# A change to a kernel

A Trainium2 kernel in raw Bass. Each change is traced through the code before it is run; then its result is given, and at the end why.

## The inputs

From the reference program:

~~~python
D_MODEL = 1024
BATCH = 1
SEQ = 512
DEPTH = 2
EPS = 1e-6
HEAD_DIM = 64
Q_BLOCK = 128
LRU_WIDTH = 512
LRU_BLOCKS = 8
LRU_BLOCK = LRU_WIDTH // LRU_BLOCKS
CONV_WIDTH = 4
LRU_C = 8.0
NSA_HEADS = 8
NSA_KV_GROUPS = 2
NSA_HPG = NSA_HEADS // NSA_KV_GROUPS
CMP_LEN = 32
CMP_STRIDE = 16
CMP_HIDDEN = 128
SLC_LEN = 64
SLC_TOPN = 8
WIN = 512
FORCE_SCORE = 1e4
DSA_HEADS = 16
DSA_KV_HEADS = 2
DSA_HPG = DSA_HEADS // DSA_KV_HEADS
IDX_HEADS = 8
IDX_DIM = 64
IDX_TOPK_MAX = 256
D_FF = -(-8 * D_MODEL // (3 * 256)) * 256
NSA_Q = NSA_HEADS * HEAD_DIM
NSA_KV = NSA_KV_GROUPS * HEAD_DIM
IN0_SIZES = (LRU_WIDTH, LRU_WIDTH, NSA_Q, NSA_KV, NSA_KV, NSA_KV, NSA_KV, NSA_KV, NSA_KV, NSA_HEADS * 3)
IN0 = sum(IN0_SIZES)
MIX0 = LRU_WIDTH + NSA_Q
IN1_SIZES = (DSA_HEADS * HEAD_DIM, DSA_KV_HEADS * HEAD_DIM, DSA_KV_HEADS * HEAD_DIM, IDX_HEADS * IDX_DIM, IDX_DIM, IDX_HEADS)
IN1 = sum(IN1_SIZES)
MIX1 = DSA_HEADS * HEAD_DIM
A_WIDTH = D_MODEL // 2
CHUNK = 128
BLOCK = 128
def setup_inputs(seed=0):
    out = dict(first_inputs(seed))
    for name, value in second_inputs(seed + 1).items():
        if name != "x":
            out[name + "_2"] = value
    return out
def setup_inputs(seed=0):
    import zlib
    import numpy as np
    out = dict(_drawn_inputs(seed))
    spreads = {}
    factors = {'l0_norm_mix': 3.32,
     'l0_norm_ffn': 2.95,
     'l0_mod_b': 2.993,
     'l0_conv_b': 4.936,
     'l0_lru_ba': 8.0,
     'l0_lru_bx': 8.0,
     'l0_cmp_pe_k': 7.447,
     'l0_cmp_w1_k': 2.783,
     'l0_cmp_w2_k': 2.684,
     'l1_norm_mix': 3.877,
     'l1_norm_ffn': 2.92,
     'l1_mod_b': 4.042,
     'even_norm_g_2': 3.423,
     'even_b_in_2': 3.221,
     'even_v_ln_g_2': 8.0,
     'even_v_ln_b_2': 8.0,
     'even_b_s_2': 6.364,
     'even_conv_b_2': 3.26,
     'even_conv_ln_g_2': 16.002,
     'even_conv_ln_b_2': 16.433,
     'odd_norm_g_2': 8.0,
     'ffn_norm_g_2': 3.054,
     'ffn_conv_b_2': 3.133,
     'final_norm_g_2': 8.092}
    for name, (base, spread) in spreads.items():
        noise = np.random.default_rng([zlib.crc32(name.encode()), seed]).standard_normal(out[name].shape)
        drawn = base * np.exp(spread * noise) if base else spread * noise
        out[name] = jnp.asarray(drawn.astype(out[name].dtype))
    for name, factor in factors.items():
        out[name] = (out[name] * factor).astype(out[name].dtype)
    return out
~~~

## The kernel

This version passes the check below. Parts that the changes do not touch are left out, as marked.

~~~python
from contextlib import ExitStack
import numpy as np
import concourse.bass as bass
from concourse import mybir
F32 = mybir.dt.float32
F32R = mybir.dt.float32r
ALU = mybir.AluOpType
ACT = mybir.ActivationFunctionType
AX_X = mybir.AxisListType.X
P = 128
D = 1024
T = 512
KB = D // P
QB = T // P
HD = 64
SCALE = HD ** -0.5
# ... lines 17 to 24 left out
CMP_LEN, CMP_STRIDE, NCMP = 32, 16, (T - 32) // 16 + 1
# ... lines 26 to 31 left out
HIGHEST = 3e38
# ... lines 33 to 77 left out
PROB_STEPS = 4
SCORES_AHEAD = 3
# ... lines 80 to 92 left out
def build(nc, A):
    with ExitStack() as ctx:
        base = (nc.sbuf_base + 63) // 64 * 64
        place = [base]
        def sb(name, shape, dt=F32, at=None):
            size = int(np.prod(shape[1:])) * 4
# ... lines 99 to 104 left out
        bank = [ctx.enter_context(nc.psum_tensor(f"bank{n}", [P, 512], F32)) for n in range(8)]
        FIRST_BANK = [bank[7], bank[4], bank[3], bank[7]]
        CHAIN = bank[6]
# ... lines 108 to 129 left out
        mask = sb("mask", [P, QB, T])
        blocks = sb("blocks", [P, 2, CMP_STRIDE, 64], at=mask_at)
        cmask = sb("cmask", [P, QB, 32])
        stat = sb("stat", [P, 3, 64])
# ... lines 134 to 138 left out
        small = sb("small", [P, QB, 24])
# ... lines 140 to 167 left out
        prob = s("prob", [P, PROB_STEPS, 2, T], 0)
        probT = s("probT", [P, 4, T], 16)
# ... lines 170 to 172 left out
        vdiag = g("vdiag", [P, 4, HD], 24.25)
# ... lines 174 to 189 left out
        cpT = v("cpT", [P, 2, QB, P], 12)
# ... lines 191 to 264 left out
        score_ready = sem("score_ready")
        masked_ready = sem("masked_ready")
        exp_ready = sem("exp_ready")
        pt_done = sem("pt_done")
        pt_even = sem("pt_even")
        pt_odd = sem("pt_odd")
        pv_done = sem("pv_done")
        factor_ready = sem("factor_ready")
        weights_ready = sem("weights_ready")
        ot_hi = sem("ot_hi")
        ot_lo = sem("ot_lo")
# ... lines 276 to 334 left out
        def taps_beside(p):
            start = 1 + sum(n for q, n in TAPS_WITH.items() if q < p)
            return range(start, start + TAPS_WITH.get(p, 0))
        def diag(k):
            return diag16[:, k, :] if k < 16 else diag_rest[:, k - 16, :]
        TAP_BANK = (7, None, 6, 5)
# ... lines 341 to 350 left out
        ADD_AT = [SQ_AT[r] - KB * (r > 0) - sum(q < r for q in LAST_BY_PE) for r in range(12)]
        FOLDED = (5, 7, 8, 9)
        first, second = (h_hi, h_lo), (g_hi, g_lo)
        FOLD_IN = {5: first, 7: second, 8: second, 9: first}
        UP_FROM = (first, first, second, first)
        DOWN_FROM = (second, second, first, second)
        OUT_IN = (first, first, second)
# ... lines 358 to 366 left out
                return modv[:, at:at + 1]
            return zero
        def out_gate(layer, ffn, n):
            if layer < 2:
# ... lines 371 to 433 stand in the diff
            own = SCORE_BANKS[run]
            fixed = max(EARLY[run], 1)
            return bank[4 + b] if n < fixed else bank[own[(2 * (n - fixed) + b) % len(own)]]
        @block.sync
        def _(sp_):
# ... lines 439 to 459 left out
            for p in range(P_FFN0):
                load_raw(p + RING, after=p + 1)
                m = PAIR_AT.get(p, 0)
# ... lines 463 to 481 left out
        def _(pool):
# ... lines 483 to 486 left out
            def split_from(p0, n):
                if n >= RING:
                    with pool.Fori(0, n // RING) as it:
                        for j in range(RING):
                            split_lo(it * RING + (p0 + j), (p0 + j) % RING)
# ... lines 492 to 508 stand in the diff
                pool.tensor_tensor(h_lo[:, of, :], ya[:, of, :], h_hi[:, of, :].bitcast(F32), ALU.subtract).then_inc(y_lo, 1)
            for n in range(KB // 2):
                pool.wait_ge(squares_ready, 2 * n + 2)
                pool.tensor_tensor(sq0[:, 2 * n, :], sq0[:, 2 * n, :], sq0[:, 2 * n + 1, :], ALU.add).then_inc(two_added, 1)
# ... lines 513 to 517 left out
            for p in range(P_Q1, P_OUT1):
                split_lo(p + RING, (p + RING) % RING)
                for n in (2 * (p - P_Q1), 2 * (p - P_Q1) + 1):
                    if n < 2 * len(INDEX) - IDX_HEADS:
# ... lines 522 to 525 left out
                        pool.tensor_tensor(score, irel[:, n % 4, 0:P * (i + 1)],
                                           mask[:, i, 0:P * (i + 1)] if hh == 0 else score, ALU.add).then_inc(idx_pool_added, 1)
# ... lines 528 to 546 left out
        def _(pe):
# ... lines 548 to 630 left out
            def spread(r, to, at):
                pe.wait_ge(inverse_ready, r + 1)
                for j in range(QB):
                    m = pe.matmul(to[:, P * j:P * j + P], root[:, at + j:at + j + 1].broadcast_to((P, P)), ident[:, :],
# ... lines 635 to 639 left out
            def column_sums_twice():
                pe.wait_ge(acc_ready, 5)
                for w, of in enumerate((acc, acc2)):
                    for j in range(QB):
                        m = pe.matmul(bank[4][:, QB * w + j:QB * w + j + 1], of[:, P * j:P * j + P], ones[:, 0:1],
                                      start=True, stop=True)
                m.then_inc(sums_ready, 2)
            def ffn(layer, p0, r):
                f, p = FC * layer, p0
                up, down = UP_FROM[layer], DOWN_FROM[layer]
                for n, size in enumerate(PARTS):
# ... lines 651 to 661 left out
                    panels(p + begun, 2 * size - begun, *up)
                    p += 2 * size
                    if layer == 1 and n == len(PARTS) - 1:
                        panels(p, KB, *down, size, moving=(f_lo_ready, f))
                    else:
                        two_first(p, *down, size, f)
                        panels(p + 2, KB - 2, *down, size)
# ... lines 669 to 713 stand in the diff
                    if ks[0] == 0:
                        pe.wait_ge(lo_ready, p + 1)
                        pe.wait_ge(bank_free, p - RING + 1)
                    for k in ks:
                        if k >= FIRST_OUT[run]:
                            pe.wait_ge(ot_lo, out_landed(run, k))
                        m = three(bank[slot][:, :], w_hi[:, slot, P * k:P * k + P], w_lo[:, slot, P * k:P * k + P],
                                  m_hi[:, k, :], m_lo[:, k, :], k == 0, k == KB - 1)
                    if ks[-1] == KB - 1:
                        m.then_inc(panel_done, 1)
                if last_panels is not None:
# ... lines 725 to 737 stand in the diff
                    out_part(p, range(KB - 1))
                for p in (p_out, p_out + 1):
                    out_part(p, range(KB - 1, KB))
            pe.wait_ge(csil_ready, 1)
# ... lines 742 to 755 left out
            def lru_gates(c):
                pe.wait_ge(conv_ready, c + 1)
                pe.wait_ge(lru_landed, 16)
                for w in range(2):
                    for b in range(2):
                        m = pe.matmul(bank[4 + w][HD * b:HD * b + HD, :], lruw[HD * b:HD * b + HD, w, c, :],
                                      xc[HD * b:HD * b + HD, c, :], start=True, stop=True)
# ... lines 763 to 977 left out
        def _(act):
            def split_hi(p, slot=None, landed=None):
# ... lines 980 to 986 left out
                act.activation(w_hi[:, slot, :], raw[:, slot, :], ACT.Copy).then_inc(hi_ready, 1)
            def split_hi_loop(it, p):
                split_hi(it * 4 + p, p % RING, it * 16 + 16 * (p // RING + 1))
            def square(r, n, src, scale=1.0):
                if n >= 2:
                    act.wait_ge(squares_added, ADD_AT[r] + n - 1)
                act.activation(sq[:, n % 2, :], src, ACT.Square, scale=scale).then_inc(squares_ready, 1)
            def take_root(r, width=D):
                of = bank[4][:, 0:QB]
                if r in LAST_BY_PE:
                    act.wait_ge(eight_ready, LAST_BY_PE.index(r) + 1)
                    of = root[:, 3 * QB:4 * QB]
                else:
                    act.wait_ge(sums_ready, r + 1)
                act.activation(root[:, 0:QB], of, ACT.Sqrt, bias=EPS, scale=1.0 / width).then_inc(root_ready, 1)
            def h_high(r):
                for k in range(KB):
# ... lines 1004 to 1006 left out
                    act.activation(h_hi[:, k, :], tn[:, k % 2, :], ACT.Identity, bias=shift(r, k)).then_inc(h_hi_ready, 1)
# ... lines 1008 to 1014 left out
            def project_folded(p0, r):
                for n in range(KB):
                    act.wait_ge(bank_free, p0 + n + 1)
                    act.activation(FOLD_IN[r][0][:, n, :], x[:, n, :], ACT.Copy, scale=gain(r, n)).then_inc(h_hi_ready, 1)
# ... lines 1019 to 1024 left out
            def ffn(layer, p0, r):
                f, p = FC * layer, p0
                for part, size in enumerate(PARTS):
                    with act.Fori(0, size // 2) as it:
                        for a in range(2):
# ... lines 1030 to 1039 left out
                            act.activation(DOWN_FROM[layer][0][:, it * 2 + a, :], prod[:, a, :], ACT.Copy).then_inc(f_hi_ready, 1)
                            split_hi_loop(it, p + 2 * a + 1 + RING)
                    p += 2 * size
                    f += size
                    if part < len(PARTS) - 1:
                        with act.Fori(0, KB // 4) as it:
                            for j in range(4):
                                split_hi_loop(it, p + j + RING)
                    elif layer in (0, 3):
                        project(p, r + 1)
                    else:
# ... lines 1051 to 1097 stand in the diff
            act.wait_ge(filled, 2)
            act.activation(sp[:, 1, :], sp[:, 0, :], ACT.Exp, scale=-1.0).then_inc(spexp, 1)
            act.wait_ge(x_landed, 16)
            for n in range(KB):
# ... lines 1102 to 1105 left out
            for j in range(QB):
                m = act.activation(root[:, j:j + 1], bank[j][:, 0:1], ACT.Sqrt, bias=EPS, scale=1.0 / D)
# ... lines 1108 to 1119 left out
            def copy_out(p):
# ... lines 1121 to 1129 left out
                act.activation(out, bank[p % RING][:, :], ACT.Copy).then_inc(bank_free, 1)
# ... lines 1131 to 1134 left out
            def lru_sigmoids(c):
                act.wait_ge(lgate_done, c + 1)
                act.activation(rt[:, c, 0:T], bank[4][:, :], ACT.Sigmoid, bias=col("ba", c)).then_inc(lsig_ready, 1)
                act.activation(inp[:, c, :], bank[5][:, :], ACT.Sigmoid, bias=col("bx", c)).then_inc(lsig_ready, 1)
            def lru_decays(cs):
                for c in cs:
# ... lines 1141 to 1143 left out
                    act.activation(decay[:, c % 2, :], rt[:, c, 0:T], ACT.Exp, scale=sp[:, 2, c:c + 1]).then_inc(ldecay_ready, 1)
                for c in cs:
                    act.wait_ge(ldecay_ready, c + 1)
                    act.activation(rt[:, c, 0:T], rt[:, c, 0:T], ACT.Tanh, scale=sp[:, 5, c:c + 1]).then_inc(ltanh_ready, 1)
# ... lines 1148 to 1150 left out
            for p in range(P_OUT0):
                if p == 2:
                    act.wait_ge(small_landed, 16)
                    act.activation(wg_hi[:, :, :], w_small[:, :, :], ACT.Copy).then_inc(gate_split, 1)
# ... lines 1155 to 1161 left out
                elif p == 7:
                    hidden_gelu(1)
                    act.dma_start(mask[:, :, :], A["causal"]).then_inc(masks_landed, 16)
# ... lines 1165 to 1168 left out
                elif p == 12:
                    act.wait_ge(cmax_ready, 1)
                    act.activation(cprob[:, :, :, :], cprob[:, :, :, :], ACT.Exp, scale=SCALE).then_inc(cexp_ready, 1)
# ... lines 1172 to 1199 left out
            def index_relu(n):
                i, hh = INDEX[n // 2][0], n % IDX_HEADS
                row = irel[:, n % 4, 0:P * (i + 1)]
# ... lines 1203 to 1207 left out
                act.activation(row, bank[4 + n % 4][:, 0:P * (i + 1)], ACT.Relu, scale=IDX_SCALE).then_inc(relu_ready, 1)
                if n >= IDX_HEADS:
                    act.drain()
                    act.activation(row, row, ACT.Copy, scale=small[:, i, hh:hh + 1]).then_inc(idx_scaled, 1)
            for n in range(IDX_HEADS):
                index_relu(n)
            for p in range(P_Q1, P_OUT1):
                act.wait_ge(panel_done, p + 1)
                act.activation(q1[:, p - P_Q1, :] if p < P_K1 else k1[:, :], bank[p % RING][:, :], ACT.Copy).then_inc(bank_free, 1)
# ... lines 1217 to 1233 left out
            act.activation(rb4[:, :], bank[5][:, :], ACT.Copy).then_inc(rb4_ready, 1)
# ... lines 1235 to 1242 left out
            for c in range(4):
# ... lines 1244 to 1250 left out
                act.activation(sg[:, c % 2, :], bank[p % RING][:, :], ACT.Sigmoid, bias=col("bgg", c)).then_inc(sg_ready, 1)
# ... lines 1252 to 1264 left out
            act.activation(lnst[:, :, 8:9], lnst[:, :, 7:8], ACT.Sqrt, bias=EPS).then_inc(vstd_ready, 1)
            act.wait_ge(pe_taps_done, 1)
            act.activation(cout[:, 3, :], bank[PE_TAP_BANK][:, :], ACT.Copy).then_inc(chunk3_ready, 1)
# ... lines 1268 to 1271 left out
            for c in range(4):
                act.wait_ge(bank_free, P_U + c + 1)
                act.activation(u2[:, c, :], u2[:, c, :], ACT.Gelu_apprx_tanh, bias=col("bu", c)).then_inc(u_ready, 1)
            for c in range(4):
                act.wait_ge(y_ready, LC + c + 1)
                act.activation(h_hi[:, c, :], ysp[:, c % 2, :], ACT.Copy).then_inc(y_hi, 1)
# ... lines 1278 to 1284 left out
            for c in range(4):
                act.wait_ge(cn_ready, c + 1)
                act.activation(h_hi[:, 4 + c, :], ysp[:, c % 2, :], ACT.Silu, bias=col("clnb", c))
                act.activation(ysp[:, c % 2, :], ysp[:, c % 2, :], ACT.Silu, bias=col("clnb", c)).then_inc(y_hi, 1)
            project_folded(P_OUT2, 7)
            act.dma_start(rope[:, :, :], A["rope"]).then_inc(rope_landed, 16)
            act.dma_start(mask[:, :, :], A["dilated"]).then_inc(masks_landed, 16)
            take_root(7)
            ffn(2, P_FFN2, 7)
            for p in range(P_Q3, P_V3):
# ... lines 1295 to 1300 left out
                for half in range(4):
                    of = half ^ 1
# ... lines 1303 to 1323 left out
        def _(dve):
            MUL, ADD, SUB = ALU.mult, ALU.add, ALU.subtract
# ... lines 1326 to 1332 left out
            def copy_tokens(p, out, at, times=None):
                panel_ready(p + 1)
                for half in range(2):
                    to = out[:, 2 * half:2 * half + 2, at:at + 2 * P]
                    if times is None:
                        dve.tensor_copy(to, tokens_of(p, half)).then_inc(bank_free, 1)
# ... lines 1339 to 1342 left out
            def add_square(r, n, into=None):
# ... lines 1344 to 1347 left out
                else:
                    dve.drain()
                    dve.tensor_tensor(into[:, :], into[:, :], sq[:, n % 2, :], ADD).then_inc(squares_added, 1)
# ... lines 1351 to 1353 left out
            def invert_root(r):
                dve.wait_ge(root_ready, r + 1)
                dve.reciprocal(root[:, QB:2 * QB], root[:, 0:QB]).then_inc(inverse_ready, 1)
# ... lines 1357 to 1368 left out
            def rstd_twice():
                dve.wait_ge(root_ready, 5)
                once, ratio, both = (root[:, QB * w:QB * w + QB] for w in (1, 2, 5))
                dve.reciprocal(once, root[:, 0:QB]).then_inc(inverse_ready, 1)
# ... lines 1373 to 1379 left out
                dve.tensor_tensor(both, root[:, 4 * QB:5 * QB], once, MUL).then_inc(inverse_ready, 1)
                dve.wait_ge(rstd_ready, 6)
            def norm_h(r, after_rstd=None):
# ... lines 1383 to 1386 left out
                def low(k):
                    dve.wait_ge(h_hi_ready, at + k + 1)
                    dve.scalar_tensor_tensor(out=h_lo[:, k, :], in0=tn[:, k % 2, :], scalar=shift(r, k),
                                             in1=h_hi[:, k, :].bitcast(F32), op0=ADD, op1=SUB).then_inc(h_lo_ready, 1)
# ... lines 1391 to 1400 left out
            def add_x(p, n, scale_by):
                panel_ready(p)
                dve.scalar_tensor_tensor(out=x[:, n, :], in0=bank[p % RING][:, :], scalar=scale_by, in1=x[:, n, :],
                                         op0=MUL, op1=ADD).then_inc(bank_free, 1)
# ... lines 1405 to 1414 left out
            def project_folded(layer, p0, r, is_ffn=False):
                to_hi, to_lo = FOLD_IN[r]
                dve.drain()
                def behind(n):
                    dve.wait_ge(h_hi_ready, KB * H_OF[r] + n + 1)
                    dve.drain()
                    dve.scalar_tensor_tensor(out=to_lo[:, n, :], in0=x[:, n, :], scalar=gain(r, n),
                                             in1=to_hi[:, n, :].bitcast(F32), op0=MUL, op1=SUB).then_inc(h_lo_ready, 1)
# ... lines 1423 to 1452 left out
            def ffn(layer, p0, r):
                f, p = FC * layer, p0
                to_hi, to_lo = DOWN_FROM[layer]
# ... lines 1456 to 1459 left out
                for part, size in enumerate(PARTS):
                    dve.drain()
                    with dve.Fori(0, size // 2) as it:
                        for a in range(2):
# ... lines 1464 to 1482 left out
                            dve.tensor_tensor(to_lo[:, it * 2 + a, :], prod[:, a, :], to_hi[:, it * 2 + a, :].bitcast(F32), SUB)\
# ... lines 1484 to 1488 left out
                    p += 2 * size
                    f += size
                    if part < len(PARTS) - 1:
                        for n in range(KB):
                            sum_mods(p + n + AHEAD)
                            add_x(p + n, n, out_gate(layer, True, n))
                    elif layer in (0, 3):
                        project(layer, p, r + 1, True)
                    else:
# ... lines 1498 to 1540 stand in the diff
                        copy_odd(n - SCORES_AHEAD)
                    if n >= early:
# ... lines 1543 to 1562 stand in the diff
                own = COLS[("g0mix", "g0ffn", "g1mix", "g1ffn")[r]]
                dve.scalar_tensor_tensor(out=gains[:, KB * r:KB * r + KB], in0=modv[:, at:at + KB], scalar=1.0,
                                         in1=cols[:, own:own + KB], op0=ADD, op1=MUL)
                dve.drain()
            def weighted(blocks_, n, to, used, between=None):
                w = blocks_.rearrange("p n (k m) -> p n k m", m=P)
                part = CHAIN[:, 0:n * P].rearrange("p (n m) -> p n m", m=P)
                dve.tensor_scalar(part, w[:, :, 0, :], csil[:, 0:1], None, MUL)
                for k in range(1, KB):
# ... lines 1572 to 1576 left out
                    m = dve.scalar_tensor_tensor(out=part if k < KB - 1 else to, in0=w[:, :, k, :], scalar=csil[:, k:k + 1],
                                                 in1=part, op0=MUL, op1=ADD)
# ... lines 1579 to 1583 left out
            def sum_pair(m, landed):
                for w in range(2):
                    dve.wait_ge(mod_landed[w], landed)
                    dve.scalar_tensor_tensor(out=modraw[:, w, :], in0=modraw[:, w, :], scalar=1.0, in1=crow[:, :],
                                             op0=MUL, op1=MUL, accum_out=modacc[:, w:w + 1]).then_inc(mod_summed, 1)
                dve.drain()
                at = COLS["modb"] + MOD_FIRST
                to, bias = (of.rearrange("p (n w) -> p n w", w=2)[:, m, :]
                            for of in (modv[:, MOD_FIRST:2 * MOD], cols[:, at:at + 2 * MOD - MOD_FIRST]))
                dve.tensor_tensor(to, modacc[:, :], bias, ADD)
# ... lines 1594 to 1636 left out
            def first_h(n):
                dve.wait_ge(mod_used, n + 1)
                dve.tensor_tensor(by_part(modv[:, 0:2 * KB], n), FIRST_BANK[n][:, 0:4].rearrange("p (w k) -> p w k", w=2),
                                  by_part(cols[:, COLS["modb"]:COLS["modb"] + 2 * KB], n), ADD).then_inc(first_added, 1)
# ... lines 1641 to 1651 left out
                for k in (2 * n, 2 * n + 1):
                    dve.wait_ge(h_hi_ready, k + 1)
                    dve.scalar_tensor_tensor(out=h_lo[:, k, :], in0=tn[:, k % 2, :], scalar=shift(0, k),
                                             in1=h_hi[:, k, :].bitcast(F32), op0=ADD, op1=SUB).then_inc(h_lo_ready, 1)
# ... lines 1656 to 1675 left out
            def lru_scan(c):
# ... lines 1677 to 1687 left out
                dve.tensor_tensor_scan(xc[:, c, :], a, inp[:, c, :], 0.0, MUL, ADD).then_inc(scanned, 1)
# ... lines 1689 to 1692 left out
            def lay_blocks(kv):
                dve.wait_ge(panel_done, kv + 1)
                for gr in range(2):
                    rows_ = slice(HD * gr, HD * gr + HD)
                    runs = bank[kv][rows_, :].rearrange("p (n l) -> p l n", l=CMP_STRIDE)
                    for run in range(2):
                        to = slice(HD * run, HD * run + HD)
# ... lines 1700 to 1703 left out
            top, total, factor, gated = (cst[:, w, :, :] for w in range(4))
# ... lines 1705 to 1722 left out
            def compressed_max():
# ... lines 1724 to 1736 left out
                dve.tensor_tensor(heads, heads, per_head(top), SUB).then_inc(cmax_ready, 1)
# ... lines 1738 to 1756 left out
            for p in range(P_OUT0):
# ... lines 1758 to 1763 left out
                elif p == 2:
                    dve.wait_ge(gate_split, 1)
                    dve.tensor_tensor(wg_lo[:, :, :], w_small[:, :, :], wg_hi[:, :, :].bitcast(F32), SUB).then_inc(gate_split, 1)
# ... lines 1767 to 1810 left out
            for half in range(2):
                both = tokens_of(P_V1, half)
                dve.tensor_copy(small[:, 2 * half:2 * half + 2, 0:IDX_HEADS], both[:, :, P:P + IDX_HEADS])
                dve.tensor_copy(v1t[:, 2 * half:2 * half + 2, :], both[:, :, 0:P]).then_inc(bank_free, 1)
# ... lines 1815 to 1856 left out
            def conv_taps(n, chunks):
                for _n in range(n):
# ... lines 1859 to 1867 left out
                    part = cout[:, 1, :] if c == 1 else bank[TAP_BANK[c]][:, :]
# ... lines 1869 to 2038 left out
def ffn_panels(wg, wu, wd):
    g, u, out, at = panel_arrays(wg), panel_arrays(wu), [], 0
    for size in PARTS:
        both = np.stack([g[at:at + size], u[at:at + size]], axis=1).reshape(2 * size, P, KB * P)
# ... lines 2043 to 2045 left out
def laid_out(a):
# ... lines 2047 to 2049 left out
    parts = [panel_arrays(w[:, n[k]:n[k] + P]) for k in ("kc", "vc")]
# ... lines 2051 to 2121 left out
    ends = np.arange(NCMP) * CMP_STRIDE + CMP_LEN - 1
# ... lines 2123 to 2125 left out
    half = HD // 2
# ... lines 2127 to 2144 left out
~~~

## The check

Each version is built for the chip and then run in the instruction-level simulator with its race detector on. The run must end, and the outputs must be finite and agree with the reference within bounds. A version can fail by a data race, a semaphore race, a deadlock, NaN or inf, wrong values, a read of memory that it has not written, or a refusal by the build. The simulator fills memory that was never written with NaN and refuses most reads of bytes that still belong to an earlier tile. The race detector takes semaphore waits and drains, with what follows from them, as order. Queue order serves between TensorE's matmuls and transposes, except in the row-tile case below; on another engine it does not order a compute instruction's write after an earlier compute instruction's read, whatever the distance. It also counts as data races, when nothing orders them, two engines on one PSUM bank and 32-partition quadrant, reads included; two matmuls from different row tiles of one tiling mode into one bank and quadrant; and two Pool instructions in which different Q7 cores both read or both write the same 16 partitions, the cores being counted from each operand's start partition. A wait on an engine's compute instruction covers its earlier compute instructions. Most reads of SBUF or PSUM bytes last written under another tensor's name are refused, padding included.

## Change 1, to the kernel above

~~~diff
--- before.py
+++ after.py
@@ -371,63 +371,102 @@
                 at = layer * MOD + (5 if ffn else 2) * KB + n
                 return modv[:, at:at + 1]
             return one
-        TURNS = ((QB - 1, 0), (QB - 2, 1))
-        PAIRS0 = [(i, c, br) for both in TURNS for c in range(4) for br in (1, 2) for i in both]
-        PAIRS1 = [(i, c, 0) for both in TURNS for c in range(KB) for i in both]
-        N_PAIR = len(PAIRS1)
-        assert len(PAIRS0) == N_PAIR
+        def widest(of):
+            return ((3,) + of,)
+        def ends(of):
+            return (2,) + of, (0,) + of
+        def middles(of, then):
+            return (1,) + of, (1,) + then
+        def five(of, then):
+            return [widest(of), ends(of), middles(of, then), ends(then), widest(then)]
+        UNITS0 = [u for c in range(4) for u in five((c, 1), (c, 2))]
+        UNITS1 = [u for c in range(0, KB, 2) for u in (widest((c, 0)), widest((c + 1, 0)), ends((c, 0)), ends((c + 1, 0)))]
+        UNITS1 += [middles((c, 0), (c + 1, 0)) for c in range(0, KB, 2)]
+        UNITS2 = [u for c in range(0, KB, 2) for u in five((c, 0), (c + 1, 0))]
+        UNITS = (UNITS0, UNITS1, UNITS2)
+        N_UNIT = len(UNITS0)
+        N_STEP = 4 * KB
+        assert all(len(units) == N_UNIT and sum(map(len, units)) == N_STEP for units in UNITS)
+        STEP_AT = [[sum(map(len, units[:n])) for n in range(N_UNIT + 1)] for units in UNITS]
+        def steps_of(run, n):
+            out, off = [], 0
+            for step, (i, c, br) in enumerate(UNITS[run][n], STEP_AT[run][n]):
+                out.append((step, off, i, c, br))
+                off += P * (i + 1)
+            assert off == T
+            return out
+        def masked_count(run, n, w, b):
+            at, size = STEP_AT[run][n], len(UNITS[run][n])
+            return 2 * (N_STEP * run + at) + b * size + w + 1
+        def stat_at(run, step, b):
+            return (2 * step + b) % 64
         def rows_of(b):
             return slice(HD * b, HD * b + HD)
-        def q_of(run, pair, b):
-            i, c, _ = pair
+        def q_of(run, i, c, b):
             return (q0, q1, q3)[run][rows_of(b), c, P * i:P * i + P]
-        def k_of(run, pair, b):
-            i, c, br = pair
+        def k_of(run, i, c, br, b):
             n = P * (i + 1)
             if run == 0:
                 return (ksT, kwT)[br - 1][rows_of(b), 0:n]
             return k1[rows_of(b), 0:n] if run == 1 else k3[rows_of(b), c, 0:n]
-        def place_of(pair, b):
-            c = pair[1]
-            return 2 * c + b
-        def v_of(run, pair, b, j):
-            _, c, br = pair
+        def v_of(run, c, br, b, j):
             if run == 0:
                 return vtok0[:, j, P * (br - 1) + HD * b:P * (br - 1) + HD * b + HD]
             if run == 1:
                 return v1t[:, j, HD * b:HD * b + HD]
-            at = HD * place_of(pair, b)
+            at = HD * (2 * c + b)
             return v3t[:, j, at:at + HD]
         EARLY = (1, 0, 2)
         INDEX = [(i, c) for i in reversed(range(1, QB)) for c in range(IDX_HEADS // 2)]
         FIRST_INDEX = IDX_HEADS // 2
-        GROUP = (4, 2, 2)
-        GROUPS = [N_PAIR // size for size in GROUP]
-        OT_AT = [sum(GROUPS[:run]) for run in range(3)]
         FIRST_OUT = (4, 0, 0)
-        def group_of(run, n):
-            return n // GROUP[run]
-        def group_ended(run, n):
-            return n >= 0 and n % GROUP[run] == GROUP[run] - 1
-        def blocks_of(run, n, of):
-            i = PAIRS1[n][0]
-            both = sorted(TURNS[0] if i in TURNS[0] else TURNS[1])
-            assert both[0] == min(PAIRS0[n][0], PAIRS0[n ^ 1][0])
-            return of[:, both[0]:both[1] + 1:both[1] - both[0], :]
-        def place_in_group(run, n):
-            i = (PAIRS0, PAIRS1, PAIRS1)[run][n][0]
-            return P * (1 if i >= QB // 2 else 0)
-        def group_bank(run, n):
-            return bank[4 + group_of(run, n) % 2]
-        def row_of(n, b, w):
-            return prob[:, PROB_SLOT[n % PROB_STEPS], b, 0:w]
-        def out_block(run, n, of):
-            k = FIRST_OUT[run] + (PAIRS0, PAIRS1, PAIRS1)[run][n][1]
-            return blocks_of(run, n, of[:, k, :].rearrange("p (i t) -> p i t", i=QB))
+        def out_bank(run, i, c):
+            if run == 1 and i == 1:
+                return bank[4 + c // 2 % 2]
+            return bank[4 + c % 2]
+        def out_column(run, i, c):
+            return P * (c % 2) if run == 1 and i == 1 else P * i
+        ENDED = ({4 + 5 * c: (c,) for c in range(4)},
+                 {},
+                 {5 * m + n: (2 * m + w,) for m in range(KB // 2) for w, n in enumerate((2, 4))})
+        for _c in range(0, KB, 2):
+            ENDED[1][2 * _c + 2] = ((_c, 0), (_c, 2))
+            ENDED[1][2 * _c + 3] = ((_c + 1, 0), (_c + 1, 2))
+            ENDED[1][2 * KB + _c // 2] = ((_c, 1),)
+        OT_AT = [sum(len(parts) for of in ENDED[:run] for parts in of.values()) for run in range(3)]
+        BANK_FREE = ({5 * c: c - 1 for c in range(2, 4)}, {}, {})
+        for _c in range(2, KB):
+            BANK_FREE[1][2 * (_c // 2 * 2) + _c % 2] = 2 * (_c - 1)
+            BANK_FREE[2][5 * (_c // 2) + 2 * (_c % 2)] = _c - 1
+        for _m in range(KB // 2):
+            BANK_FREE[1][2 * KB + _m] = 2 * KB - 2 + _m
+        def ended(run, n):
+            return ENDED[run].get(n, ()) if n >= 0 else ()
+        def events_until(run, n):
+            return OT_AT[run] + sum(len(parts) for at, parts in ENDED[run].items() if at <= n)
+        def out_part_of(run, part, of):
+            if run != 1:
+                return of[:, FIRST_OUT[run] + part, :]
+            c, i = part
+            if i == 1:
+                return of[:, c:c + 2, P:2 * P]
+            return of[:, c, P * i:P * i + (2 * P if i == 2 else P)]
+        def bank_part_of(run, part):
+            if run != 1:
+                return bank[4 + part % 2][:, :]
+            c, i = part
+            if i == 1:
+                return out_bank(1, 1, c)[:, 0:2 * P].rearrange("p (c t) -> p c t", c=2)
+            return out_bank(1, i, c)[:, P * i:P * i + (2 * P if i == 2 else P)]
+        def row_of(n, b, off, w):
+            return prob[:, PROB_SLOT[n % PROB_STEPS], b, off:off + w]
         def out_landed(run, k):
-            return OT_AT[run] + GROUPS[run] // 2 + k - FIRST_OUT[run] + 1
+            c = k - FIRST_OUT[run]
+            last = max(n for n in ENDED[run] if any(part == c or run == 1 and part in ((c, 1), (c - 1, 1)) and part[0] // 2 == c // 2
+                                                    for part in ENDED[run][n]))
+            return events_until(run, last)
         def odd_by_scalar(run, n):
-            return run == 0 and n % 2 == 0 or run == 1 and n < N_PAIR // 2
+            return run == 0 and n % 4 == 0 or run == 1 and n < N_UNIT // 2
         SCORE_BANKS = ((0, 1, 6, 7), (0, 1, 6, 7), (6, 7, 0, 1))
         PROB_SLOT = (0, 2, 3, 1)
         def score_bank(run, n, b):
@@ -492,17 +531,19 @@
                 for p in range(p0 + n // RING * RING, p0 + n):
                     split_lo(p, p % RING)
             def weights(run, n):
-                at = N_PAIR * run + n
-                w, u = P * ((PAIRS0, PAIRS1, PAIRS1)[run][n][0] + 1), 2 * at % 64
-                both = prob[:, PROB_SLOT[n % PROB_STEPS], :, 0:w]
-                pool.wait_ge(factor_ready, at + 1)
-                pool.tensor_tensor(both, both, stat[:, 2, u:u + 2].rearrange("p (b o) -> p b o", o=1)
-                                   .broadcast_to((P, 2, w)), ALU.mult).then_inc(weights_ready, 1)
+                steps = steps_of(run, n)
+                pool.wait_ge(factor_ready, N_UNIT * run + n + 1)
+                for step, off, i, _, _ in steps:
+                    w, u = P * (i + 1), stat_at(run, step, 0)
+                    both = prob[:, PROB_SLOT[n % PROB_STEPS], :, off:off + w]
+                    m = pool.tensor_tensor(both, both, stat[:, 2, u:u + 2].rearrange("p (b o) -> p b o", o=1)
+                                           .broadcast_to((P, 2, w)), ALU.mult)
+                m.then_inc(weights_ready, 1)
             def attention(run):
-                for n in range(EARLY[run], N_PAIR):
+                for n in range(EARLY[run], N_UNIT):
                     weights(run, n)
-                    if run == 0 and n in (8, 9, 10, 11):
-                        recurrence_low(n - 8)
+                    if run == 0 and n in (6, 7, 8, 9):
+                        recurrence_low(n - 6)
             def recurrence_low(c):
                 pool.wait_ge(y_hi, c + 1)
                 of = (2, 3, 0, 1)[c]
@@ -669,45 +710,47 @@
                     p += KB
                     f += size
             def attention(run, p_out, last_panels=None):
-                pairs_, at = (PAIRS0, PAIRS1, PAIRS1)[run], N_PAIR * run
+                at = N_UNIT * run
                 def scores(n):
                     if run == 0 and n == 0:
                         pe.wait_ge(bank_free, P_VS)
                         pe.wait_ge(cpt_copied, 2)
                     if 0 < n < EARLY[run]:
-                        pe.wait_ge(masked_ready, 2 * at + 2 * n)
+                        pe.wait_ge(masked_ready, masked_count(run, n, 0, 0) - 1)
                     elif n > max(EARLY[run], 1):
-                        pe.wait_ge(masked_ready, 2 * (at + n) + 2 - len(SCORE_BANKS[run]))
-                    w = P * (pairs_[n][0] + 1)
-                    for b in range(2):
-                        pe.matmul(score_bank(run, n, b)[:, 0:w], q_of(run, pairs_[n], b), k_of(run, pairs_[n], b),
-                                  start=True, stop=True).then_inc(score_ready, 1)
+                        pe.wait_ge(masked_ready, masked_count(run, n - 1, 0, 0) - 1)
+                    for w, (_, off, i, c, br) in enumerate(steps_of(run, n)):
+                        for b in range(2):
+                            m = pe.matmul(score_bank(run, n, b)[:, off:off + P * (i + 1)], q_of(run, i, c, b),
+                                          k_of(run, i, c, br, b), start=True, stop=True)
+                            if w == len(UNITS[run][n]) - 1:
+                                m.then_inc(score_ready, 1)
                 def turn(n):
                     pe.wait_ge(weights_ready, at + n + 1)
                     for b, copied in enumerate((pt_even, pt_odd)):
                         if n:
                             pe.wait_ge(copied, at + n)
-                        for j in range(pairs_[n][0] + 1):
+                        for j in range(QB):
                             m = pe.transpose(bank[2 + b][:, P * j:P * j + P],
                                              prob[:, PROB_SLOT[n % PROB_STEPS], b, P * j:P * j + P], ident[:, :])
                         m.then_inc(pt_done, 1)
                 def values(n):
-                    g, out, at_col = group_of(run, n), group_bank(run, n), place_in_group(run, n)
-                    if n % GROUP[run] == 0 and g >= 2:
-                        pe.wait_ge(ot_lo, OT_AT[run] + g - 1)
-                    i, c, br = pairs_[n]
-                    if run == 0 and n % GROUP[run] == 0:
+                    if n in BANK_FREE[run]:
+                        pe.wait_ge(ot_lo, events_until(run, BANK_FREE[run][n]) if run == 1 else OT_AT[run] + BANK_FREE[run][n])
+                    if run == 0 and n % 5 == 0:
+                        c = n // 5
                         for b in range(2):
-                            pe.matmul(out[rows_of(b), 0:2 * P].rearrange("p (i t) -> p i t", i=2),
-                                      vdiag[:, 2 * (c % 2) + b, :], blocks_of(run, n, cpT[:, c // 2, :, :]),
-                                      start=True, stop=False)
+                            pe.matmul(out_bank(0, 0, c)[rows_of(b), :].rearrange("p (i t) -> p i t", i=QB),
+                                      vdiag[:, 2 * (c % 2) + b, :], cpT[:, c // 2, :, :], start=True, stop=False)
                     pe.wait_ge(pt_even, at + n + 1)
                     pe.wait_ge(pt_odd, at + n + 1)
-                    for j in range(i + 1):
-                        for b in range(2):
-                            m = pe.matmul(out[rows_of(b), at_col:at_col + P], v_of(run, pairs_[n], b, j),
-                                          probT[:, 2 * (n % 2) + b, P * j:P * j + P], start=(run > 0 and j == 0),
-                                          stop=(j == i and (run > 0 or group_ended(run, n))))
+                    for _, off, i, c, br in steps_of(run, n):
+                        out, to = out_bank(run, i, c), out_column(run, i, c)
+                        for j in range(i + 1):
+                            for b in range(2):
+                                m = pe.matmul(out[rows_of(b), to:to + P], v_of(run, c, br, b, j),
+                                              probT[:, 2 * (n % 2) + b, off + P * j:off + P * j + P],
+                                              start=(run > 0 and j == 0), stop=(j == i and (run > 0 or n % 5 == 4)))
                     m.then_inc(pv_done, 1)
                 def out_part(p, ks):
                     slot, (m_hi, m_lo) = p % RING, OUT_IN[run]
@@ -725,13 +768,13 @@
                     last_panels(lambda j: scores(j // 2) if j in range(0, 2 * EARLY[run], 2) else None)
                 for n in range(EARLY[run], SCORES_AHEAD):
                     scores(n)
-                for n in range(N_PAIR):
-                    if n + SCORES_AHEAD < N_PAIR:
+                for n in range(N_UNIT):
+                    if n + SCORES_AHEAD < N_UNIT:
                         scores(n + SCORES_AHEAD)
                     turn(n)
                     if n:
                         values(n - 1)
-                values(N_PAIR - 1)
+                values(N_UNIT - 1)
                 if run == 0:
                     pe.wait_ge(y_lo, LC)
                 for p in (p_out, p_out + 1):
@@ -1051,47 +1094,43 @@
                         project_folded(p, 5 if layer == 1 else 8)
                     p += KB
             def exponentials(run, n):
-                w = P * ((PAIRS0, PAIRS1, PAIRS1)[run][n][0] + 1)
                 for b in range(2):
-                    u = 2 * (N_PAIR * run + n) + b
-                    row = row_of(n, b, w)
-                    act.wait_ge(masked_ready, u + 1)
-                    act.activation(row, row, ACT.Exp, bias=stat[:, 0, u % 64:u % 64 + 1], scale=-1.0,
-                                   accum_out=stat[:, 1, u % 64:u % 64 + 1]).then_inc(exp_ready, 1)
+                    for w, (step, off, i, _, _) in enumerate(steps_of(run, n)):
+                        u, row = stat_at(run, step, b), row_of(n, b, off, P * (i + 1))
+                        act.wait_ge(masked_ready, masked_count(run, n, w, b))
+                        act.activation(row, row, ACT.Exp, bias=stat[:, 0, u:u + 1], scale=-1.0,
+                                       accum_out=stat[:, 1, u:u + 1]).then_inc(exp_ready, 1)
             def attention(run):
-                pairs_, at = (PAIRS0, PAIRS1, PAIRS1)[run], N_PAIR * run
+                at = N_UNIT * run
                 def copy_even(n):
                     act.wait_ge(pt_done, 2 * (at + n) + 1)
                     if n >= 2:
                         act.wait_ge(pv_done, at + n - 1)
-                    w = P * (pairs_[n][0] + 1)
-                    act.activation(probT[:, 2 * (n % 2), 0:w], bank[2][:, 0:w], ACT.Copy).then_inc(pt_even, 1)
+                    act.activation(probT[:, 2 * (n % 2), :], bank[2][:, :], ACT.Copy).then_inc(pt_even, 1)
                     if odd_by_scalar(run, n):
                         act.wait_ge(pt_done, 2 * (at + n) + 2)
-                        act.activation(probT[:, 2 * (n % 2) + 1, 0:w], bank[3][:, 0:w], ACT.Copy).then_inc(pt_odd, 1)
+                        act.activation(probT[:, 2 * (n % 2) + 1, :], bank[3][:, :], ACT.Copy).then_inc(pt_odd, 1)
                 def recurrence_high(c):
                     act.wait_ge(y_ready, c + 1)
                     of = (2, 3, 0, 1)[c]
                     act.activation(h_hi[:, of, :], ya[:, of, :], ACT.Copy).then_inc(y_hi, 1)
                 def out_high(n):
-                    act.wait_ge(pv_done, at + n + 1)
-                    act.activation(out_block(run, n, OUT_IN[run][0]),
-                                   group_bank(run, n)[:, 0:2 * P].rearrange("p (i t) -> p i t", i=2), ACT.Copy)\
-                        .then_inc(ot_hi, 1)
-                for n in range(N_PAIR):
+                    for part in ended(run, n):
+                        act.wait_ge(pv_done, at + n + 1)
+                        act.activation(out_part_of(run, part, OUT_IN[run][0]), bank_part_of(run, part), ACT.Copy)\
+                            .then_inc(ot_hi, 1)
+                for n in range(N_UNIT):
                     if n >= SCORES_AHEAD:
                         copy_even(n - SCORES_AHEAD)
                     if n >= EARLY[run]:
                         exponentials(run, n)
-                    if run == 0 and n in (5, 6, 7, 8):
-                        recurrence_high(n - 5)
-                    if group_ended(run, n - SCORES_AHEAD - 1):
-                        out_high(n - SCORES_AHEAD - 1)
-                for n in range(N_PAIR - SCORES_AHEAD, N_PAIR):
+                    if run == 0 and n in (4, 5, 6, 7):
+                        recurrence_high(n - 4)
+                    out_high(n - SCORES_AHEAD - 1)
+                for n in range(N_UNIT - SCORES_AHEAD, N_UNIT):
                     copy_even(n)
-                    if group_ended(run, n - 1):
-                        out_high(n - 1)
-                out_high(N_PAIR - 1)
+                    out_high(n - 1)
+                out_high(N_UNIT - 1)
             act.dma_start(ident[:, :], A["ident"]).then_inc(consts_landed, 16)
             act.wait_ge(consts_landed, 32)
             act.activation(csil[:, :], cols[:, COLS["c"]:COLS["c"] + KB], ACT.Silu).then_inc(csil_ready, 1)
@@ -1498,43 +1537,42 @@
                         project_folded(layer, p, 5 if layer == 1 else 8, True)
                     p += KB
             def masked(run, n, b):
-                i, u = (PAIRS0, PAIRS1, PAIRS1)[run][n][0], 2 * (N_PAIR * run + n) + b
-                w = P * (i + 1)
-                dve.wait_ge(score_ready, u + 1)
+                dve.wait_ge(score_ready, 2 * (N_UNIT * run + n) + b + 1)
                 if n >= PROB_STEPS:
-                    dve.wait_ge(pt_done, u - b - 2 * PROB_STEPS + 2)
-                dve.tensor_tensor_reduce(row_of(n, b, w), score_bank(run, n, b)[:, 0:w], mask[:, i, 0:w],
-                                         -SCALE, HIGHEST, ADD, ALU.min, stat[:, 0, u % 64:u % 64 + 1])\
-                    .then_inc(masked_ready, 1)
+                    dve.wait_ge(pt_done, 2 * (N_UNIT * run + n - PROB_STEPS) + 2)
+                for step, off, i, _, _ in steps_of(run, n):
+                    w, u = P * (i + 1), stat_at(run, step, b)
+                    dve.tensor_tensor_reduce(row_of(n, b, off, w), score_bank(run, n, b)[:, off:off + w], mask[:, i, 0:w],
+                                             -SCALE, HIGHEST, ADD, ALU.min, stat[:, 0, u:u + 1])\
+                        .then_inc(masked_ready, 1)
             def invert(run, n):
-                at = N_PAIR * run + n
-                u = 2 * at % 64
-                dve.wait_ge(exp_ready, 2 * at + 2)
-                factor = stat[:, 2, u:u + 2]
-                m = dve.reciprocal(factor, stat[:, 1, u:u + 2])
+                steps = steps_of(run, n)
+                u = stat_at(run, steps[0][0], 0)
+                dve.wait_ge(exp_ready, masked_count(run, n, len(steps) - 1, 1))
+                m = dve.reciprocal(stat[:, 2, u:u + 2 * len(steps)], stat[:, 1, u:u + 2 * len(steps)])
                 if run == 0:
-                    i, c, br = PAIRS0[n]
-                    gate = small[:, i, :].rearrange("p (b c n) -> p c n b", b=2, n=3)[:, c, br, :]
                     dve.drain()
-                    m = dve.tensor_tensor(factor, factor, gate, MUL)
+                    for step, _, i, c, br in steps:
+                        u = stat_at(run, step, 0)
+                        gate = small[:, i, :].rearrange("p (b c n) -> p c n b", b=2, n=3)[:, c, br, :]
+                        m = dve.tensor_tensor(stat[:, 2, u:u + 2], stat[:, 2, u:u + 2], gate, MUL)
                 m.then_inc(factor_ready, 1)
             def attention(run, beside=None, times=0):
-                pairs_, at = (PAIRS0, PAIRS1, PAIRS1)[run], N_PAIR * run
-                half = N_PAIR // 2 - 1
+                at = N_UNIT * run
+                until = 2 * KB - 2
                 def copy_odd(n):
                     dve.wait_ge(pt_done, 2 * (at + n) + 2)
                     if n >= 2:
                         dve.wait_ge(pv_done, at + n - 1)
-                    w = P * (pairs_[n][0] + 1)
-                    dve.tensor_copy(probT[:, 2 * (n % 2) + 1, 0:w], bank[3][:, 0:w]).then_inc(pt_odd, 1)
+                    dve.tensor_copy(probT[:, 2 * (n % 2) + 1, :], bank[3][:, :]).then_inc(pt_odd, 1)
                 def out_low(n):
-                    dve.wait_ge(ot_hi, OT_AT[run] + group_of(run, n) + 1)
                     to_hi, to_lo = OUT_IN[run]
-                    dve.tensor_tensor(out_block(run, n, to_lo),
-                                      group_bank(run, n)[:, 0:2 * P].rearrange("p (i t) -> p i t", i=2),
-                                      out_block(run, n, to_hi).bitcast(F32), SUB).then_inc(ot_lo, 1)
+                    for w, part in enumerate(ended(run, n)):
+                        dve.wait_ge(ot_hi, events_until(run, n - 1) + w + 1)
+                        dve.tensor_tensor(out_part_of(run, part, to_lo), bank_part_of(run, part),
+                                          out_part_of(run, part, to_hi).bitcast(F32), SUB).then_inc(ot_lo, 1)
                 early = EARLY[run]
-                for n in range(N_PAIR):
+                for n in range(N_UNIT):
                     if n >= early:
                         masked(run, n, 0)
                     if n >= SCORES_AHEAD and not odd_by_scalar(run, n - SCORES_AHEAD):
@@ -1543,20 +1581,19 @@
                         masked(run, n, 1)
                     if n > early:
                         invert(run, n - 1)
-                    if group_ended(run, n - SCORES_AHEAD - 2):
-                        out_low(n - SCORES_AHEAD - 2)
+                    out_low(n - SCORES_AHEAD - 2)
                     if run == 0 and n in (0, 1):
                         recurrence_gated(n)
-                    if run == 1 and n < half:
-                        for _ in range((n + 1) * times // half - n * times // half):
+                    if run == 1 and n < until:
+                        for _ in range((n + 1) * times // until - n * times // until):
                             beside()
-                invert(run, N_PAIR - 1)
-                for n in range(N_PAIR - SCORES_AHEAD, N_PAIR):
+                invert(run, N_UNIT - 1)
+                for n in range(N_UNIT - SCORES_AHEAD, N_UNIT):
                     if not odd_by_scalar(run, n):
                         copy_odd(n)
-                    if group_ended(run, n - 2):
-                        out_low(n - 2)
-                out_low(N_PAIR - 1)
+                    out_low(n - 2)
+                out_low(N_UNIT - 2)
+                out_low(N_UNIT - 1)
                 dve.drain()
             def set_gains(r):
                 at = (r // 2) * MOD + (1 if r % 2 == 0 else 4) * KB
~~~

### Trace

1. The diff, in order.
- Tables: pairs (16 per run at QB=4, KB=8) become 20 units per run whose blocks fill 512 columns; new `STEP_AT`, `masked_count`, `stat_at`, `ENDED`, `BANK_FREE`, output-part helpers; `OT_AT` is recomputed.
- Pool `weights`: one multiply per step, one `weights_ready` per unit; `recurrence_low` moves to n 6..9.
- PE `scores`, `turn`, `values`: banks 0,1,6,7 for scores, 2/3 transposes, 4/5 outputs.
- ACT `exponentials`, `copy_even`, `out_high`; `recurrence_high` at n 4..7.
- DVE `masked`, `invert`, `copy_odd`, `out_low`, `beside` pacing.

2. Sizes. `five` holds 1+2+2+2+1 = 8 steps; widths are 4, 3+1, 2+2, 1+3, 4 blocks, each 512 columns. `UNITS0` is 4·5 = 20 units and 32 steps. `UNITS1` is 4·4+4 = 20 units with 4·6+4·2 = 32 steps. `UNITS2` is 20 and 32. The asserts hold. A class-free comprehension in a function sees `widest`, so the names resolve. `ends` was a table function name; a later `ends = np.arange(...)` stands in another function.

3. Stat slots. `stat_at` is (2·step+b)%64, over 32 steps exactly 0..63 per run. Across runs, a slot repeats one run later. `invert` takes `u:u+2*len(steps)`, last step 31 gives 62:64, in range. Within a unit, step slots are contiguous. Reuse of stat[:,0] in the next run: DVE writes after ACT's Exp read of the previous run; `invert` waited on every `exp_ready`. stat[:,1] written by ACT after DVE's reciprocal read: ACT's `masked_ready` wait in the next run covers earlier DVE instructions. stat[:,2] written by DVE after Pool's read: DVE's `pt_done` wait covers it, since PE waited `weights_ready`.

4. `masked_count`: DVE issues, per unit, b=0 steps then b=1 steps, each one increment. Unit at 1 with run 0, size 2, at=1: base 2; w=0,b=0 gives 3; w=1,b=1 gives 2+2+1+1 = 6. Next unit starts at base 6. Correct. ACT's `exp_ready` runs in the same b-major order, so `masked_count(..., len-1, 1)` is also the right exponent count: unit 0 gives 2, two increments. Does each `masked` wait order the Exp after its own stat write? Yes, it is on that instruction's own increment.

5. Score banks. Run 0: `fixed` = max(1,1) = 1, so n=0 uses bank 4/5; n=1 uses own[0],own[1]; n=2 own[2],own[3]; n=3 banks 0,1 again. Reuse at n must follow `masked(n-2, b=1)`. PE waits `masked_count(run, n-1, 0, 0) - 1`, the base of unit n-1, that is, all of unit n-2. For n=3: base of unit 2 is 2·3 = 6, all of units 0,1. Good. Run 2: fixed=2, own (6,7,0,1); n=2 has banks 6,7, n=3 0,1, n=4 6,7 with wait n>2. n=3 waits unit 1 done (banks 4+b early), harmless; n=2 issues after earlier code. For 0<n<EARLY, n=1 of run 2 waits all of unit 0 before rewriting banks 4/5. Run 1: EARLY 0, fixed 1; as run 0, with n=0 in banks 4/5, whose earlier releases sit outside the diff but the same position is used as before.

6. Are the two matmuls of one unit across row tiles a conflict? b=0 uses partitions 0..63, row tile 0, into one bank; b=1 uses rows 64..127 into another bank. All steps of b go to bank b, so a bank sees one row tile. Closed. `start=True` on the second step clears bits over the bank, not data, by the Trainium skill's PSUM page; each block is one matmul, so no sum is lost.

7. Score increment: only the last step increments, for b=0 then b=1. `masked(b=0)` waits 2·unit+1; the increment is on the last step's b=0 matmul, and earlier PE matmuls of the same bank are covered. But the b=0 wait passes while b=1's last matmul runs into another bank; no clash.

8. First outputs in bank 4/5 versus score bank 4/5 at n=0. `values(0)` writes bank 4 after `pt_even`/`pt_odd` of unit 0, except the run 0 `cpT` matmul, issued before those waits. `values(0)` is called after `turn(1)`, which waits `weights_ready` 2 and hence unit 0's masking. Closed.

9. Accumulation in run 0. Bank 4+c%2 gets `cpT` with `start=True` at n%5==0 over all 512 columns in rows of b (two quadrants each), then 5 units with `start=False`. Blocks: i=3 and others each for br 1 and 2: `five((c,1),(c,2))` gives (3,1); (2,1),(0,1); (1,1),(1,2); (2,2),(0,2); (3,2). Each i appears in both branches. The operand is `vdiag` K=128 against V with K=128; both full row tiles. `cpT[:, c//2]` is [P,QB,P]: 512 columns. Closed.

10. Accumulation in runs 1 and 2: `start` at j==0 for each block. Block i=2 finishes all j before block i=0 starts, so one group is open per bank×quadrant; b halves are different quadrants. In `middles` of run 1, i=1 for c and c+1 go to the same bank `4 + c//2%2`, columns 0 and 128, sequentially. In run 2 `middles((c,0),(c+1,0))` writes different banks. Closed.

11. `probT` offsets: weights of a step with width (i+1)P at `off`, transposed blocks at `off+P*j`. `turn` moves all four blocks, which the unit fills. Middle unit: off 0 and 256, i=1. `v_of` for run 0 takes its step's br. Correct.

12. Events. `ENDED[0]` is {4,9,14,19}; `ENDED[1]`: _c=0 gives units 2,3,16; _c=2 gives 6,7,17; _c=4 gives 10,11,18; _c=6 gives 14,15,19. In `UNITS1` order for c=0: widest c=0 at unit 0, widest c=1 at 1, ends at 2, 3. Parts (c,0) [block 0] and (c,2) [blocks 2,3]: block 3 came from unit 0. Good: 8·2+4 = 20 events. `ENDED[2]`: m: 5m+2 → 2m, 5m+4 → 2m+1. Unit 5m is (3,c), 5m+1 (2,c),(0,c), 5m+2 (1,c),(1,c+1): head c complete. Good. `OT_AT` = 0, 4, 24; run 2 adds 8.

13. `BANK_FREE`. Run 0: {10:1, 15:2}, wait `ot_lo` ≥ 1 and 2. Head 2 in bank 4 follows head 0 = event 1; head 3 follows head 1 = event 2. Good. Run 2: _c=2 → key 5, value 1; _c=3 → key 7, value 2. Head 2 begins at unit 5 in bank 4, needing head 0's event 1. Head 3 first writes bank 5 at unit 5·1+2 = 7 (its middle), needing event 2. Head 1 in run 2 starts at unit 2, fresh.

14. Run 1 `BANK_FREE`: _c=2 → key 4, value 2; _c=3 → key 5, value 4; ... _c=7 → key 13, value 12; then key 16+m, value 14+m. Waits `events_until(1, value)`: key 4 waits events to unit 2 = 4+2, which frees bank 4 of c=0. Key 5 to unit 4 = events of units 2,3 = 8; counts at 4 include unit 3. Good. Key 16 waits until 14: head 6 in bank 4. Key 17 (c=2, bank 5): until 15, head 7. Key 18 (bank 4): until 16. Key 19 until 17. All match.

15. Could these waits deadlock? Key 16: event of unit 14 by DVE `out_low(n-5)`: for unit 14 at DVE n=19. PE reaches `values(16)` at loop n=17, after `scores` of 19 were clipped: at n=16 it issues scores(19). ACT's `out_high(14)` is at n=18; DVE at n=19 first does `masked(19,0)`, needing scores(19), issued at PE n=16. `copy_odd(16)` at DVE n=19 needs turn(16) (PE n=16) and pv_done for unit 14 (at+15), `values(14)` at PE n=15. `invert(18)` needs Exp(18). `out_low(14)` then runs. ACT n=19 `copy_even(16)` likewise. PE n=17 `turn(17)` before values(16) waits `weights_ready` 18, `pt_even` 17: ACT n=19. No cycle. Key 17 needs unit 15's low: ACT `out_high(15)` at n=19; DVE `out_low(15)` in the tail at n=17 (n-2). The tail calls copy_odd(17) first, needing turn(17) and pv_done of unit 15. PE values(17) is in loop n=18 after turn(18), which waits `pt_odd` for 17. DVE copy_odd(17) needs values(15) only. Closed. Key 18, unit 16: tail n=18 after copy_odd(18); PE turn(18) precedes values(17). ACT tail n=17 does `out_high(16)` after `copy_even(17)`. Closed. Key 19, unit 17: ACT tail n=18, DVE tail n=19 after copy_odd(19), which needs turn(19) and values(17), both before values(19). Closed.

16. Earlier: run 2 key 5 waits head 0 (unit 2), DVE `out_low(2)` at n=7; PE values(5) is at loop n=6, having issued scores(9). DVE n=7 needs copy_odd(4), values(2), fine. Key 7 needs unit 4: DVE n=9; `masked(9,0)` waits scores(9) issued at n=6 and pt_done of unit 5; `copy_odd(6)` needs turn(6) and values(4); `invert(8)` fine. Run 1 key 4 needs unit 2, DVE n=7: masked(7) needs scores(7) at PE n=4; values(4) is at n=5. Key 5 needs unit 3, DVE n=8: scores(8) at n=5; values(5) at n=6. `copy_odd` is by ACT for n<10. Closed.

17. Are all events emitted? ACT loop covers out_high to 19-4 = 15; the tail 16,17,18, then 19. DVE loop to 14; tail n=17,18,19 gives 15,16,17, then 18 and 19. Order of `ot_hi`: `events_until(run, n-1)+w+1`; for n=0 the count is `OT_AT`. Good.

18. ACT's even copies while `out_high` reads bank 4/5: does PE write the same bank×quadrant at that time? Run 1 unit 2 ends head 0 in bank 4 at parts (0,0),(0,2); next PE write to bank 4 is unit 4, waiting on both lows. Run 0: head 0 ends unit 4, units 5..9 use bank 5. Run 2: head 0 ends at unit 2, head 1 at bank 5 until 4. ACT read versus DVE read: DVE waits `ot_hi` for w only. In run 1 unit 2 has two parts, (0,0) and (0,2), both in bank 4. ACT does high part 0, then high part 1; DVE waits only for event 1 before reading bank 4 for low part 0, while ACT's second activation still reads bank 4 in the same quadrants. Does anything hold DVE? `events_until(1,1)+0+1` = 5 passes after the first activation; the second ACT instruction is issued without a wait on DVE.

19. What could separate them: ACT's second `wait_ge(pv_done, at+n+1)` is already met. DVE at n=7 does other work first in time, but no semaphore names the second high copy. Does DVE's prior wait cover it? DVE n=7 `masked(7)`, `invert(6)` waits Exp(6), ACT n=6: `out_high(2)` is at ACT n=6 after exponentials(6), so not covered by `invert(6)`. `copy_odd` is not DVE's in run 1 before 10. Then `out_low(2)` follows directly, with the wait of 5 only. `masked(7,1)` waits scores(7) and pt_done of unit 3 (turn 3, PE n=3), and `turn(3)` needs no later ACT work. So the pair, ACT reading bank 4 columns 256..511 and DVE reading columns 0..127, is unordered on all 128 partitions.

20. Forecast weighing. The check counts two engines on one bank and quadrant, reads included, and the Trainium skill's PSUM page says reads against reads on disjoint columns raise the collision too. Everything else traced closes; counts and values agree. The two-part units of run 1 (2, 3, 6, ...) are expected to be reported as a PSUM bank race, since detection goes by ordering and not by luck of timing.

Verdict before the run: it fails with a data race (chance of passing: 10 in 100).

### Result

The version failed with a data race.

~~~text
PsumBankConflict: PSUM bank conflict (core 0): DVE READ(bank4) and the earlier Activation READ(bank4) both use PSUM bank 4, partitions 0-31, and nothing orders them: the earlier instruction is Activation instruction #441 and engine DVE is only synchronized with Activation instructions through #440.
Prior Instruction I-11660 : ACT Activation wait:S[pv_done]>=23 out=[dt.float32r@h_hi_50_set+256:[[4096, 128], [1, 256]]] in=[dt.float32@bank4_set+256:[[512, 128], [1, 256]], 0, 1, 0] func=ActivationFunctionType.Copy  update:S[ot_hi]++1
Current Instruction I-15081 : DVE TensorTensor wait:S[ot_hi]>=5 out=[dt.float32r@h_lo_51_set:[[4096, 128], [1, 128]]] in=[dt.float32@bank4_set:[[512, 128], [1, 128]], dt.float32@h_hi_50_set:[[4096, 128], [1, 128]]] op=AluOpType.subtract  update:S[ot_lo]++1
~~~

## Trying a fix

Steps 18 and 19 found this. Activation #441, reading bank4 from column 256 after pv_done 23, is unit 2's second high part in run 1; the DVE subtract waits only ot_hi 5, which #440 satisfies. It must wait for count 6; units 3, 6, 7, 10, 11, 14 and 15 likewise.

~~~diff
--- before.py
+++ after.py
@@ -1568,6 +1568,6 @@
                 def out_low(n):
                     to_hi, to_lo = OUT_IN[run]
-                    for w, part in enumerate(ended(run, n)):
-                        dve.wait_ge(ot_hi, events_until(run, n - 1) + w + 1)
+                    for part in ended(run, n):
+                        dve.wait_ge(ot_hi, events_until(run, n))
                         dve.tensor_tensor(out_part_of(run, part, to_lo), bank_part_of(run, part),
                                           out_part_of(run, part, to_hi).bitcast(F32), SUB).then_inc(ot_lo, 1)
~~~

Waiting for events_until(run, n) puts both Activation reads of a unit before either DVE read of its bank. Single-part units keep their counts. Both highs are issued consecutively without waiting on DVE, so no cycle arises, and later reuse of the bank already waits for the lows. The remaining risk is a later fault that this one hid, in left-out code or at the boundaries between runs. Chance of passing: 77 in 100.

The patched version passed the check.

The pass confirms that waiting for all of a unit's highs before its first subtract orders the reported reads, in the simulator only, as the patched version was not run on a chip. The patch cures the fault. It gives up the overlap of the first subtract with the second activation, which one shared bank forbids anyway. The second part's wait is redundant. The printed code shows no other place to mend.

## Why change 1 failed

A PSUM bank × quadrant admits one engine at a time, reads included, as the check states, and the reported pair reads disjoint columns. So the first subtract has to be ordered against every activation that reads its bank, not only the one that fills its own columns. As both activations are issued without waiting on DVE, it has to wait for the last of them.

Before the change each group had one activation and one subtract. The wait `OT_AT[run] + group_of(run, n) + 1` therefore covered the group's only ACT read of the bank.

A chip could be harmed too, where the two reads overlap in time: the Trainium skill's PSUM page reports ScalarE and VectorE reads of one bank and quadrant raising `PSUM_COLLISION`, disjoint columns included, with mostly wrong data.

The trace in hindsight. The forecast was right, by the right cause. Steps 18 and 19 decided it.

There are two false side counts. Step 1: "pairs (16 per run" should be 32, since `PAIRS1` is 2 turns × 8 values of c × 2 blocks, and `PAIRS0` is 2×4×2×2. Step 2: the fourth width "1+3" should be 3+1, because `ends(then)` lists block 2 first. Neither touches the finding.

Step 5 left the earlier release of run 1's first score banks to lines outside the diff, and step 19 does not see the body of `beside`. The race report shows that nothing there orders the pair. The patched version's pass supports the deadlock and accumulation traces in the simulator.

To carry over. When one copy out of a PSUM bank is split into several instructions on one engine, check that a second engine's access to the same bank and quadrant is ordered before or after each of them, not only after the one whose columns it needs. Where all the copies come first, that means a wait for the last.
